# A change to a kernel

A Trainium2 kernel in Tile. Each change is traced through the code before it is run; then its result is given, and at the end why.

## The inputs

From the reference program:

~~~python
D_MODEL = 1024
BATCH = 1
SEQ = 1024
DEPTH = 1
HEAD_DIM = 64
BRANCH_WIDTH = D_MODEL // 2
A_GROUPS = ((128, 1), (512, 4), (2048, 16))
A_HEADS = BRANCH_WIDTH // HEAD_DIM
B_HEADS = BRANCH_WIDTH // HEAD_DIM
B_KV_HEADS = B_HEADS // 4
M_HEADS = 4
M_HEAD_DIM = BRANCH_WIDTH // M_HEADS
N_MEM = 256
GRID_W = 64
ROPE_THETA = 10000.0
Q_BLOCK = 128
NORM_EPS = 1e-6
NEG_INF = -1e30
N_BRANCHES = 3
A_QKV = 3 * len(A_GROUPS) * A_HEADS * HEAD_DIM
B_Q = B_HEADS * HEAD_DIM
B_KV = B_KV_HEADS * HEAD_DIM
M_Q = M_HEADS * M_HEAD_DIM
SPLIT_SIZES = (A_QKV, B_Q, B_KV, B_KV, M_Q, BRANCH_WIDTH, BRANCH_WIDTH, BRANCH_WIDTH, N_BRANCHES * D_MODEL)
IN_WIDTH = A_QKV + B_Q + 2 * B_KV + M_Q + 3 * BRANCH_WIDTH + N_BRANCHES * D_MODEL
kernel_name = 'hybrid_dilated_axial_memory_block'
_drawn_inputs = setup_inputs
def setup_inputs(seed: int = 0) -> dict:
    key = jax.random.key(seed)
    ks = jax.random.split(key, 16)
    nrm = jax.random.normal
    f32 = jnp.float32
    return {
        'x': nrm(ks[0], (BATCH, SEQ, D_MODEL), f32),
        'mem': nrm(ks[1], (BATCH, N_MEM, D_MODEL), f32),
        'g_pre': 1.0 + 0.05 * nrm(ks[2], (DEPTH, D_MODEL), f32),
        'w_in': nrm(ks[3], (DEPTH, D_MODEL, IN_WIDTH), f32) * D_MODEL ** -0.5,
        'b_merge': 0.1 * nrm(ks[4], (DEPTH, N_BRANCHES * D_MODEL), f32),
        'q_norm': 1.0 + 0.05 * nrm(ks[5], (DEPTH, HEAD_DIM), f32),
        'k_norm': 1.0 + 0.05 * nrm(ks[6], (DEPTH, HEAD_DIM), f32),
        'g_mem': 1.0 + 0.05 * nrm(ks[7], (DEPTH, D_MODEL), f32),
        'w_mem_kv': nrm(ks[8], (DEPTH, D_MODEL, 2 * M_Q), f32) * D_MODEL ** -0.5,
        'w_br_a': nrm(ks[9], (DEPTH, BRANCH_WIDTH, D_MODEL), f32) * BRANCH_WIDTH ** -0.5,
        'w_br_b': nrm(ks[10], (DEPTH, BRANCH_WIDTH, D_MODEL), f32) * BRANCH_WIDTH ** -0.5,
        'w_br_m': nrm(ks[11], (DEPTH, BRANCH_WIDTH, D_MODEL), f32) * BRANCH_WIDTH ** -0.5,
        'w_out': nrm(ks[12], (DEPTH, D_MODEL, D_MODEL), f32) * D_MODEL ** -0.5,
        'g_post': 1.0 + 0.05 * nrm(ks[13], (DEPTH, D_MODEL), f32),
    }
def setup_inputs(seed=0):
    import zlib
    import numpy as np
    out = dict(_drawn_inputs(seed))
    spreads = {}
    factors = {'q_norm': 10.486, 'k_norm': 3.782, 'g_mem': 8.0, 'w_br_a': 5.11}
    for name, (base, spread) in spreads.items():
        noise = np.random.default_rng([zlib.crc32(name.encode()), seed]).standard_normal(out[name].shape)
        drawn = base * np.exp(spread * noise) if base else spread * noise
        out[name] = __import__('jax').numpy.asarray(drawn.astype(out[name].dtype))
    for name, factor in factors.items():
        out[name] = (out[name] * factor).astype(out[name].dtype)
    return out
~~~

## The kernel

This version passes the check below. Parts that the changes do not touch are left out, as marked.

~~~python
from contextlib import ExitStack
import numpy as np
import concourse.bass as bass
import concourse.tile as tile
from concourse import mybir
from concourse._compat import with_exitstack
F32 = mybir.dt.float32
R = mybir.dt.float32r
AF = mybir.ActivationFunctionType
OP = mybir.AluOpType
AX = mybir.AxisListType
D = 1024
S = 1024
# ... lines 14 to 18 left out
C_ID, C_GP, C_GM, C_BM, C_END = 0, 130, 138, 146, 426
# ... lines 20 to 40 left out
def block(ctx: ExitStack, tc: tile.TileContext, x, xT, memT, cst, msk, bcst, tabA, gpost,
          wu, wv, wb, wmem, wbr, wout, out):
    nc = tc.nc
    V, A, G, PE = nc.vector, nc.scalar, nc.gpsimd, nc.tensor
    const = ctx.enter_context(tc.tile_pool(name="const", bufs=1))
    hp = ctx.enter_context(tc.tile_pool(name="hp", bufs=1))
    wp = ctx.enter_context(tc.tile_pool(name="wp", bufs=2))
# ... lines 48 to 51 left out
    bank = {}
    def phase_psum(name, s2=0, s1=0, t=0, o=0):
        assert 2 * s2 + s1 + t + o <= 6
        bank["n"] = (s2, s1, t, o)
        bank["i"] = 0
        bank["pool"] = tc.tile_pool(name=name, bufs=1, space=bass.MemoryType.PSUM, reuse_waits="tile")
        bank["p"] = bank["pool"].__enter__()
    def end_psum():
        bank["pool"].__exit__(None, None, None)
    def pss():
        return bank["p"].tile([P, 2, 512], F32, name="sc", tag="s2", bufs=bank["n"][0])
    def pss1():
        return bank["p"].tile([P, 512], F32, name="s1", tag="s1", bufs=bank["n"][1])
    def pst():
        bank["i"] += 1
        return bank["p"].tile([P, 4, 128], F32, name="tr", tag="t", bufs=bank["n"][2])
    def pso():
        return bank["p"].tile([P, 512], F32, name="ov", tag="o", bufs=bank["n"][3])
    phase_psum("ps_m", s1=3, t=2, o=1)
    cs = const.tile([P, C_END], F32, name="cs")
    nc.sync.dma_start(cs, cst)
    ident = cs[:, C_ID:C_ID + 128]
# ... lines 74 to 83 left out
    def split(dst_h, dst_l, src):
        A.activation(dst_h, src, AF.Copy)
        V.tensor_tensor(dst_l, src, dst_h.bitcast(F32), op=OP.subtract)
    extra = []
    def load_w(src, n=1024):
# ... lines 89 to 94 left out
        split(wh[:, :n], wl[:, :n], raw[:, :n])
# ... lines 96 to 98 left out
    def passes(out_ps, terms):
        n = len(terms)
        for i, (a, b) in enumerate(terms):
            PE.matmul(out_ps, a, b, start=i == 0, stop=i == n - 1)
# ... lines 103 to 108 left out
    ctx.enter_context(tc.manual_schedule(engines={mybir.EngineType.PE}))
    hh = [hp.tile([P, S], R, name=f"hh{k}") for k in range(8)]
    hl = [hp.tile([P, S], R, name=f"hl{k}") for k in range(8)]
    def dense(w, half, dst):
        wh, wl = w
        t = slice(half * 512, half * 512 + 512)
        for k in range(8):
            PE.matmul(dst, wh[:, k, :], hh[k][:, t], start=k == 0, stop=False)
            yield 216
            PE.matmul(dst, wh[:, k, :], hl[k][:, t], start=False, stop=False)
            yield 216
            PE.matmul(dst, wl[:, k, :], hh[k][:, t], start=False, stop=k == 7)
# ... lines 121 to 196 left out
    startp, st = pool("start")
# ... lines 198 to 206 left out
    xk = [st.tile([P, S], F32, name=f"xk{k}") for k in range(8)]
    acc = st.tile([P, S], F32, name="acc")
    def cols_of(col, acc, n):
        p = pst()
        for T in range(n):
            PE.transpose(p[:, T, :], acc[:, T * 128:T * 128 + 128], ident)
        V.tensor_reduce(col, p[:, :n], axis=AX.X, op=OP.add)
    def rows_of(col, n):
        p = pst()
        for T in range(n):
            PE.transpose(p[:, T, :], col[:, T:T + 1].to_broadcast([P, 128]), ident)
        return p[:, :n].rearrange("p a b -> p (a b)")
    def x_tile(k):
        g = cs[:, C_GP + k:C_GP + k + 1]
        for e in range(2):
            t = slice(e * 512, e * 512 + 512)
# ... lines 223 to 236 left out
    def load_wb(c0):
        raws, th, tl = fetch_wb(c0)
        for i in range(2):
            nc.sync.dma_start(raws[i], wb[:, 4 * i:4 * i + 4, c0:c0 + 256])
            split(th[:, 4 * i:4 * i + 4], tl[:, 4 * i:4 * i + 4], raws[i])
        return th, tl
    def proj_tok(w, T, dst):
        th, tl = w
        t = slice(T * 128, T * 128 + 128)
        for k in range(8):
            PE.matmul(dst, hh[k][:, t], th[:, k], start=k == 0, stop=False)
            yield 109
            PE.matmul(dst, hl[k][:, t], th[:, k], start=False, stop=False)
            yield 109
            PE.matmul(dst, hh[k][:, t], tl[:, k], start=False, stop=k == 7)
            yield 109
    def qk_norm_rope(p, nh, T, Ct, St, post, dst):
# ... lines 254 to 266 left out
        for j in range(2):
            a, b = slice(32 * j, 32 * j + 32), slice(32 - 32 * j, 64 - 32 * j)
# ... lines 269 to 271 left out
    kt = []
    def k_norm(p, T):
        n = (slice(None), slice(T, T + 2))
        t1, t2 = kt[0][:, T // 2], kt[1][:, T // 2]
        A.activation(t2, p, AF.Square)
        ss = st.tile([P, 2, 2], F32, name="kss", bufs=4)
# ... lines 278 to 283 left out
        for j in range(2):
            a, b = slice(32 * j, 32 * j + 32), slice(32 - 32 * j, 64 - 32 * j)
# ... lines 286 to 288 left out
    late = []
    def kv_out(n, kn):
        tp = pst()
        for t in range(2):
            PE.transpose(tp[:, t, :], kn[:, t].rearrange("p a b -> p (a b)"), ident)
        kd = KS[:, :, n * 256:n * 256 + 256]
        for kv in range(2):
            src = tp[kv * 64:kv * 64 + 64, 0:2, :].rearrange("p t q -> p (t q)")
# ... lines 297 to 300 left out
    def kv_proj():
        banks = [pss1(), pss1(), pss1(), pso()]
        th, tl = wkv
        for k in range(8):
            if k == 7:
                rstd_cols()
            for T in range(NT):
                dst = banks[T // 2][:, T % 2 * 256:T % 2 * 256 + 256]
                t = slice(T * 128, T * 128 + 128)
                for i, (a, b) in enumerate([(hh[k][:, t], th[:, k]), (hl[k][:, t], th[:, k]), (hh[k][:, t], tl[:, k])]):
                    PE.matmul(dst, a, b, start=k == 0 and T % 2 == 0 and i == 0, stop=k == 7 and T % 2 == 1 and i == 2)
# ... lines 312 to 320 left out
    def mem_prep(c):
        mh.append(st.tile([P, 4, 256], R, name=f"mh{c}", tag=f"xk{2 + c}"))
        mlo.append(st.tile([P, 4, 256], R, name=f"ml{c}", tag=f"xk{4 + c}"))
# ... lines 324 to 327 left out
    def mem_sq(c):
        if c == 0:
            mm.extend(st.tile([P, 256], F32, name=f"macc{i}") for i in range(2))
        q = st.tile([P, 4, 256], F32, name=f"msq{c}", tag="acc")
# ... lines 332 to 336 left out
    def kn_mult(n):
        t1, ss = part[n]
        kn = st.tile([P, 2, 2, 64], F32, name="kn", bufs=4)
# ... lines 340 to 346 left out
    def kv_gen(banks):
        def src(n):
            return banks[n].rearrange("q (t h d) -> q t h d", t=2, h=4)[:, :, 0:2], 2 * n
        for i in range(2):
            kt.append(st.tile([P, 4, 2, 2, 64], F32, name=f"kt{i}", tag=f"xk{6 + i}"))
# ... lines 352 to 366 left out
        for T in range(NT):
# ... lines 368 to 374 left out
    def split_wkv(i):
        split(wkv[0][:, 2 * i:2 * i + 2], wkv[1][:, 2 * i:2 * i + 2], raws[i // 2][:, i % 2 * 2:i % 2 * 2 + 2])
    for k in range(8):
        if k % 2 == 0:
            load_wkv(k // 2)
        for e in range(2 if k == 0 else 1):
            t = slice(e * 512, e * 512 + 512) if k == 0 else slice(0, S)
            nc.sync.dma_start(xk[k][:, t], xT[k, :, t])
    bt = st.tile([P, 1024], F32, name="bt")
# ... lines 384 to 388 left out
    for nm in ("Ck", "Sk", "Cq", "Sq"):
        tabs[nm] = (st if nm[1] == "k" else mb).tile([P, NT, 64], F32, name=nm)
# ... lines 391 to 403 left out
    fp["p"] = st
# ... lines 405 to 408 left out
    for c in range(2):
        t = st.tile([P, 4, 256], F32, name=f"mt{c}", tag=f"xk{c}")
# ... lines 411 to 414 left out
    for n in range(3, -1, -1):
        late.append(lambda n=n: kv_out(n, kns[n]))
# ... lines 417 to 421 left out
    def mem_norm_a():
        mm.append(st.tile([P, 2], F32, name="col"))
# ... lines 424 to 426 left out
    def mem_norm_b():
        mm.append(st.tile([P, 256], F32, name="mbc"))
        V.tensor_copy(mm[3], rows_of(mm[2], 2))
    def kv_prep(u):
        raw = wp.tile([P, 1024], F32, name="wr", bufs=WR)
        nc.sync.dma_start(raw, wmem[u])
        wh = wp.tile([P, 1024], R, name="wh")
        wl = wp.tile([P, 1024], R, name="wl")
        A.activation(wh, raw, AF.Copy)
        V.tensor_tensor(wl, raw, wh.bitcast(F32), op=OP.subtract)
        return wh.rearrange("p (k f) -> p k f", k=8), wl.rearrange("p (k f) -> p k f", k=8)
    def kv_evac(u, p):
        t = st.tile([P, 256], F32, name="kvt", bufs=2)
        V.scalar_tensor_tensor(t, p[:, 0:256], -M_SCALE if u < 4 else 1.0, mm[3], op0=OP.mult, op1=OP.mult)
        if u < 4:
            split(kmh[:, u], kml[:, u], t)
        else:
            def tail():
                tp = pst()
                for j in range(2):
                    PE.transpose(tp[:, j, :], t[:, j * 128:j * 128 + 128], ident)
                split(vmh[:, :, u - 4, :], vml[:, :, u - 4, :], tp[:, 0:2, :])
            late.append(tail)
    def add_kv(u):
        def gen(w):
            wh, wl = w
            p = psd()
            for k in range(8):
                if u == 0 and k == MN_A:
                    mem_norm_a()
                if u == 0 and k == MN_B:
                    mem_norm_b()
                for i, (a, b) in enumerate([(wh[:, k, :], mh[k // 4][:, k % 4]), (wh[:, k, :], mlo[k // 4][:, k % 4]), (wl[:, k, :], mh[k // 4][:, k % 4])]):
                    PE.matmul(p[:, 0:256], a, b, start=k == 0 and i == 0, stop=k == 7 and i == 2)
                    yield 109
                if u and k == KV_K and late:
                    late.pop()()
            kv_evac(u, p)
        queue.append((lambda: kv_prep(u), gen, 24 * 109.0))
    MQ = {}
    def mq_unit(h):
        def evac(half, p):
            if half == 0:
                MQ[h] = (mt_.tile([P, S], R, name="mqh", bufs=1), mt_.tile([P, S], R, name="mql", bufs=1))
            qh, ql = MQ[h]
            t = slice(half * 512, half * 512 + 512)
            split(qh[:, t], ql[:, t], p)
            if late:
                late.pop()()
        add_unit(wu[U_MQ + h], evac)
    for u in range(8):
        add_kv(u)
    mq_unit(0)
    weave(8)
    close(startp)
    qp, ql_ = pool("qn")
    QN = [ql_.tile([P, 8, 64], F32, name=f"qn{T}") for T in range(NT)]
    mtp, mt_ = pool("mt")
    fp["p"] = mt_
    def m_att(h):
        qh, ql = MQ[h]
        for _ in range(4):
            yield 250
        st = {}
        def scores(n):
            sv = pss1().rearrange("p (t k) -> p t k", t=2)
            nm = mt_.tile([P, 2], F32, name="mnm", bufs=3)
            l = mt_.tile([P, 2], F32, name="mls", bufs=3)
            pm = mt_.tile([P, 2, 256], F32, name="pm", bufs=2)
            for j in range(2):
                t = slice((2 * n + j) * 128, (2 * n + j) * 128 + 128)
                passes(sv[:, j], [(qh[:, t], kmh[:, h]), (qh[:, t], kml[:, h]), (ql[:, t], kmh[:, h])])
            V.tensor_reduce(nm, sv, axis=AX.X, op=OP.min)
            V.tensor_tensor(nm, nm, rcol[:, 2 * n:2 * n + 2], op=OP.mult)
            for j in range(2):
                A.activation(pm[:, j], sv[:, j], AF.Exp, scale=nrcol[:, 2 * n + j:2 * n + j + 1], bias=nm[:, j:j + 1],
                             accum_out=l[:, j:j + 1])
            rl = mt_.tile([P, 2], F32, name="mrl", bufs=4)
            V.reciprocal(rl, l)
            for j in range(2):
                fp["mv"] = V.tensor_scalar(pm[:, j], pm[:, j], rl[:, j:j + 1], None, op0=OP.mult)
            st[n] = pm
        def trans(n):
            pm = st[n]
            tp = pst().rearrange("p (k t) q -> p k t q", k=2)
            for kt in range(2):
                for j in range(2):
                    PE.transpose(tp[:, kt, j, :], pm[:, j, kt * 128:kt * 128 + 128], ident)
            ph = mt_.tile([P, 2, 256], R, name="mph", bufs=2)
            pl = mt_.tile([P, 2, 256], R, name="mpl", bufs=2)
            split(ph, pl, tp.rearrange("p k t q -> p k (t q)"))
            st[n] = (ph, pl)
        def pv(n):
            ph, pl = st.pop(n)
            o = pso()
            terms = []
            for kt in range(2):
                terms += [(vmh[:, kt, h], ph[:, kt]), (vmh[:, kt, h], pl[:, kt]), (vml[:, kt, h], ph[:, kt])]
            passes(o[:, 0:256], terms)
            om = mt_.tile([P, 256], F32, name="om", bufs=2)
            A.activation(om, o[:, 0:256], AF.Copy)
            nc.sync.dma_start(od[2, h, :, n * 256:n * 256 + 256], om)
        for n in range(7):
            if n < 4:
                scores(n)
            yield 654
            if 0 <= n - 2 < 4:
                trans(n - 2)
            yield 436
            if 0 <= n - 3 < 4:
                pv(n - 3)
            yield 654
    M_COST = 1000.0 + 7 * (654 * 2 + 436.0)
    def out_block(k):
        d = {}
        def load():
            d["w"] = [mt_.tile([P, 2, 512], F32, name=f"ow{j}") for j in range(2)]
            for j in range(2):
                nc.sync.dma_start(d["w"][j].rearrange("p a b -> p (a b)"), wout[k + 4 * j])
            (d["B11"], d["B12"]), (d["B21"], d["B22"]) = [[t[:, 0], t[:, 1]] for t in d["w"]]
        def keep(nm):
            nc.sync.dma_start(wod[("B11", "B21", "T1", "T2").index(nm), k], d[nm])
        def keep_split(nm):
            t = mt_.tile([P, 1024], R, name="os")
            split(t[:, 0:512], t[:, 512:1024], d[nm])
            nc.sync.dma_start(wos[("B22", "T3", "T4").index(nm), k], t.bitcast(F32))
        def sub(nm, x, y):
            d[nm] = d["B12"] if nm == "T1" else mt_.tile([P, 512], F32, name="od", bufs=2)
            V.tensor_tensor(d[nm], d[x], d[y], op=OP.subtract)
            if nm in ("T1", "T2"):
                keep(nm)
        pieces = [lambda: [keep("B11"), keep("B21")], lambda: sub("T3", "B22", "B12"), lambda: keep_split("T3"),
                  lambda: sub("T1", "B12", "B11"), lambda: sub("T2", "B22", "T1"), lambda: sub("T4", "B21", "T2"),
                  lambda: keep_split("T4"), lambda: keep_split("B22")]
        gap = [lambda: None]
        def tied(x):
            with tc.issue_after(fp["mv"].ins):
                x()
        return [load] + gap * 33 + [f for x in pieces for f in [lambda x=x: tied(x)] + gap]
    for k in range(4):
        pend.extend(out_block(k))
    queue.append((lambda: load_wb(0), lambda w: b_q(0, w), PROJ))
    mq_unit(1)
    queue.append((lambda: load_wb(256), lambda w: b_q(1, w), PROJ))
    mq_unit(2)
    mq_unit(3)
    add_gate(2, 2)
    early[len(queue)] = lambda: load_w(wu[U_G + 11])
    weave(1)
    weave(2, m_att(0), M_COST, 1.2)
    weave(2, m_att(1), M_COST, 1.2)
    weave(1, m_att(2), M_COST, 1.0)
    weave(1, m_att(3), M_COST, 1.0)
    while pend:
        pend.pop(0)()
    close(mtp)
    close(mbp)
    close(mlp)
    end_psum()
    phase_psum("ps_b", s1=2, t=3, o=1)
    def first_values():
        hl_ = []
        for i in range(2):
            raw = wp.tile([P, 1024], F32, name="wr", bufs=WR)
            nc.sync.dma_start(raw.rearrange("p (k f) -> p k f", k=2), wv[VG[1], :, 2 * i:2 * i + 2])
            hl_ += [(raw[:, half[j]], wp.tile([P, 1024], R, name=("wh", "wl")[j])) for j in range(2)]
        for raw, t in hl_:
            split(t[:, half[0]], t[:, half[1]], raw)
        return [t for _, t in hl_]
    half = [slice(0, 512), slice(512, 1024)]
    with tc.tile_pool(name="ba", bufs=1, reuse_waits="tile") as ba:
        fp["p"] = ba
        QQ = {}
        def q_prep(T):
            if T:
                QQ[T] = (ba.tile([P, 8, 128], R, name="QH", bufs=2), ba.tile([P, 8, 128], R, name="QL", bufs=2))
            QH, QL = [v.rearrange("p (j e) q -> p e j q", e=2) for v in QQ[T]]
            tp = pst()
            for j in range(4):
                PE.transpose(tp[:, j, :], QN[T][:, 2 * j:2 * j + 2].rearrange("p a b -> p (a b)"), ident)
            for e in range(2):
                a, b = slice(e * 64, e * 64 + 64), slice(64 - e * 64, 128 - e * 64)
                A.activation(QH[a, e], tp[a], AF.Copy)
                fp["copy"] = A.activation(QH[b, e], tp[a], AF.Copy)
            for e in range(2):
                a = slice(e * 64, e * 64 + 64)
                V.tensor_tensor(QL[0:64, e], tp[a], QH[a, e].bitcast(F32), op=OP.subtract)
        KB = ba.tile([P, 2, S], R, name="KB")
        QQ[0] = (ba.tile([P, 8, 128], R, name="QH", bufs=2), ba.tile([P, 8, 128], R, name="QL", bufs=2))
        lh = ba.tile([P, 512], R, name="blh")
        ll = ba.tile([P, 512], R, name="bll")
        lsum = [ba.tile([P, 512], F32, name=f"bl{i}") for i in range(2)]
        one = ba.tile([P, 1], R, name="one")
        nmt = [ba.tile([P, 68], F32, name=f"bnm{i}") for i in range(2)]
        def b_const():
            with tc.issue_after(fp["copy"].ins):
                A.activation(KB[64:68], ones[64:68, :, None].to_broadcast([4, 2, S]), AF.Copy, scale=-1.0)
            with tc.issue_after(fp["last"].ins):
                V.tensor_copy(KB[0:64], KS[0:64].bitcast(F32))
            G.tensor_copy(one, ones)
            for t in nmt:
                V.memset(t, 0.0)
        def token_block(k):
            x1, x2 = [ba.tile([P, S], F32, name=f"tx{j}", bufs=1) for j in range(2)]
            for j, t in enumerate((x1, x2)):
                nc.sync.dma_start(t, xT[k + 4 * j])
                A.activation(t, t, AF.Copy, scale=cs[:, C_GP + k + 4 * j:C_GP + k + 4 * j + 1])
            (b11, b12), (b21, b22) = [[t[:, h] for h in half] for t in (x1, x2)]
            T = [ba.tile([P, 512], F32, name=f"tb{j}", bufs=1) for j in range(4)]
            def sub(j, x, y):
                def fn():
                    V.tensor_tensor(T[j], x, y, op=OP.subtract)
                    nc.sync.dma_start(tsd[j, k], T[j])
                return fn
            return [sub(0, b12, b11), sub(2, b22, b12), sub(1, b22, T[0]), sub(3, b21, T[1])]
        MT = {}
        def memory_load(k):
            if k % 2 == 0:
                t = [ba.tile([P, S], F32, name=f"tx{j}", bufs=1) for j in range(2)]
                MT[k] = [[x[:, h] for h in half] for x in t]
            else:
                t = [ba.tile([P, 512], F32, name=f"tb{j}", bufs=1) for j in range(4)]
                MT[k] = [t[0:2], t[2:4]]
            for src, dst in zip((od, g2d), MT[k]):
                for j in range(2):
                    nc.sync.dma_start(dst[j], src[2, k, :, half[j]])
        def memory_gate(k, j):
            o, g = [x[j] for x in MT[k]]
            with tc.issue_after(fp["last" if k < 2 else "shift"].ins):
                V.scalar_tensor_tensor(o, o, 0.5, g, op0=OP.mult, op1=OP.mult)
            nc.sync.dma_start(od[2, k, :, half[j]], o)
        MEMORY = {108: (0,), 110: (1,), 115: (0, 0), 117: (0, 1), 119: (1, 0), 121: (1, 1), 122: (2,), 124: (3,),
                  139: (2, 0), 140: (2, 1), 142: (3, 0), 143: (3, 1)}
        def b_att():
            st = {}
            blocks = []
            def row_max(i, x):
                T, kv = divmod(i, 2)
                j, c = divmod(x, 2)
                if x == 0:
                    st[i] = dict(n=ba.tile([P, 4, 2], F32, name="bn2", bufs=2))
                QH, _ = QQ[T]
                s = pst().rearrange("p a b -> p (a b)")
                PE.matmul(s, QH[:, kv * 4 + j], KS[:, kv, c * 512:c * 512 + 512], start=True, stop=True)
                fp["last"] = V.tensor_reduce(st[i]["n"][:, j, c:c + 1], s, axis=AX.X, op=OP.min)
                if x == 7:
                    V.tensor_reduce(nmt[i % 2][:, 64:68], st[i]["n"], axis=AX.X, op=OP.min)
            def shift(i):
                T, kv = divmod(i, 2)
                tp = pst()
                PE.transpose(tp[0:68, 0, :], nmt[i % 2], ident)
                fp["shift"] = V.tensor_tensor(QQ[T][1][64:68, 4 * kv:4 * kv + 4], tp[64:68, 0:1, :].to_broadcast([4, 4, 128]),
                                ident[64:68, 64:68, None].to_broadcast([4, 4, 128]), op=OP.mult)
            def scores(i, kt):
                T, kv = divmod(i, 2)
                d = st[i]
                QH, QL = QQ[T]
                s = pss1()
                t, h = slice(kt * 128, kt * 128 + 128), slice(4 * kv, 4 * kv + 4)
                PE.matmul(s, KS[:, kv, t], QH[:, h], start=True, stop=False)
                PE.matmul(s, KB[0:68, kv, t], QL[0:68, h], start=False, stop=True)
                pp = ba.tile([P, 512], F32, name="bp", bufs=BP)
                A.activation(pp, s, AF.Exp, scale=-1.0)
                if kt == 1:
                    G.tensor_tensor(lsum[i % 2], d[0], pp, op=OP.add)
                elif kt > 1:
                    G.tensor_tensor(lsum[i % 2], lsum[i % 2], pp, op=OP.add)
                d[kt] = pp
            def pv(i):
                T, kv = divmod(i, 2)
                d = st[i]
                o = pso()
                for kt in range(NT):
                    e = kt % 2
                    PE.matmul(o[e * 64:e * 64 + 64], VS[:, kt, kv], d.pop(kt), start=kt < 2, stop=kt >= NT - 2)
# ... lines 702 to 704 left out
                split(lh, ll, lsum[i % 2])
            def final(i):
                T, kv = divmod(i, 2)
                d = st.pop(i)
                lt = pst().rearrange("p a b -> p (a b)")[0:1]
# ... lines 710 to 773 left out
    end_psum()
    phase_psum("ps_v", s1=6)
# ... lines 776 to 798 left out
    VR.update(S3=VR["A21"], S4=VR["A12"])
# ... lines 800 to 813 left out
    def split_at(i, k):
# ... lines 815 to 819 left out
        split(*parts_of(SB[i, k]), VR[an][:, k])
        if bn[0] == "T":
            h, l = parts_of(TB_[i, k])
            split(h, l, l.bitcast(F32))
    def tokens_at(i, k, j):
        bn = PRODUCTS[i][1]
        c = slice(j * 128, j * 128 + 128)
# ... lines 827 to 834 left out
    def v_store(r, g, T, src, late):
        A.activation(r, src, AF.Copy, scale=rcol[:, T:T + 1])
        (nc.sync if late else nc.scalar).dma_start(vdr[g, :, T * 128:T * 128 + 128].rearrange("p t f -> t p f"),
# ... lines 838 to 883 left out
    def kt_split(nm, k):
        h, l = parts_of(KT[nm, k])
        split(h, l, l.bitcast(F32))
# ... lines 887 to 909 left out
    def k_own(n):
# ... lines 911 to 913 left out
        split(h, l, KR[n, 0])
# ... lines 915 to 917 left out
    def k_block(n, nm):
        t = vb.tile([P, 1024], R, name=("vS10", "vS11", "vS20", "vS21")[next(s_turn) % 4])
        split(*parts_of(t), k_part(n, 3) if nm == "A22" else SF[{"S1": 0, "S2": 1, "S3": 2, "S4": 1}[nm]])
# ... lines 921 to 998 left out
    def v3_split(nm):
        h, l = wslot(0), wslot(1)
        split(h, l, V3[nm])
# ... lines 1002 to 1012 left out
    half_cols = [slice(0, 256), slice(256, 512)]
# ... lines 1014 to 1035 left out
    for n in range(28):
# ... lines 1037 to 1039 left out
        for j in range(4):
            (bh, bl), w = tokens_at(i, k, j), SB[i, k]
            wh_, wl_ = parts_of(w)
            for q, (a, b) in enumerate(((bh, wh_), (bl, wh_), (bh, wl_))):
                PE.matmul(now[j], a, b, start=k == 0 and q == 0, stop=k == 3 and q == 2)
# ... lines 1045 to 1083 left out
    for n in range(28):
# ... lines 1085 to 1090 left out
        for j in range(4):
            c = slice(j * 128, j * 128 + 128)
            for q, (a, b) in enumerate(((bh[:, c], wh_[:, k]), (bl[:, c], wh_[:, k]), (bh[:, c], wl_[:, k]))):
                PE.matmul(now[j // 2][:, half_cols[j % 2]], a, b, start=k == 0 and j % 2 == 0 and q == 0,
# ... lines 1095 to 1120 left out
    def pair_product(n, an):
        more = an in ("S2", "S3", "A22") or an == "S4" and n < last
# ... lines 1123 to 1126 left out
        for k in range(4):
            bh, bl = k_tokens(TOKENS[an], k)
            for q, (a, b) in enumerate(((ah[:, k], bh), (ah[:, k], bl), (al[:, k], bh))):
                PE.matmul(BANK[n, c], a, b, start=k == 0 and q == 0 and not more, stop=k == 3 and q == 2,
# ... lines 1131 to 1146 left out
    def op_split(t, k):
        split(hh[k][:, t], hl[k][:, t], OPM[t, k])
# ... lines 1149 to 1274 left out
    end_psum()
    phase_psum("ps_a", s1=2, t=4)
    cbp, cb = pool("cb", "right")
    aap, aa = pool("aa")
    with ExitStack():
# ... lines 1280 to 1290 left out
        def pickers():
            i96 = ident[0:96, 0:96]
# ... lines 1293 to 1301 left out
        def item(p_, g):
            blocks = key_blocks(g)
            d, st, raws = {}, {}, {}
            full = [i for i, b in enumerate(blocks) if b[1] == 128]
            part = [i for i, b in enumerate(blocks) if b[1] == 64]
            place = {b: (vfull, i + i // 2 * 2 if g == 1 else i) for i, b in enumerate(full)}
            place.update({b: (vpart, i if g == 1 else 4 * i) for i, b in enumerate(part)})
            def values(x):
                v = vdr[g, p_]
                if g == 2:
                    vv = v.rearrange("(u r) f -> u r f", r=16)
                    for h in range(2):
                        hs = slice(h * 64, h * 64 + 64)
                        nc.sync.dma_start(vfull[hs, 4 * x:4 * x + 4].rearrange("p b z d -> p (b z) d"),
                                          vv[:, 8 * x:8 * x + 8, hs])
                    return
                if g == 0:
                    b0, b1 = (0, 4) if x == 0 else (4, 7)
                    nc.sync.dma_start(vfull[:, b0:b1].rearrange("p b h d -> p b (h d)"),
                                      v[64 + 128 * b0:64 + 128 * b1].rearrange("(b q) f -> q b f", q=128))
                else:
                    nc.sync.dma_start(vfull[:, 4 * x:4 * x + 2].rearrange("p b h d -> p b (h d)"),
                                      v.rearrange("(u r) f -> u r f", r=4)[64:192, 2 * x:2 * x + 2])
                for z in range(2):
                    zs, f = slice(z * 64, z * 64 + 64), slice(z * 64, z * 64 + 64)
                    if g == 0:
                        nc.sync.dma_start(vpart[zs, 4 * x, z], v[960 * x:960 * x + 64, f])
                    else:
                        for e in range(2):
                            nc.sync.dma_start(vpart[zs, 4 * x + e:4 * x + 4:2, z], v[768 * e:768 * e + 256].rearrange(
                                "(q r) f -> q r f", r=4)[:, 2 * x:2 * x + 2, f])
            def blocks_of(T):
                lo, hi, _ = window(g, T)
                return [(i, c - lo, m) for i, (c, m) in enumerate(blocks) if lo <= c < hi]
            def turned(T, h):
                lo, hi, _ = window(g, T)
                return hi - lo == 192 and (h == 0) == (blocks_of(T)[0][2] == 64)
            def spans(T, h):
                lo, hi, _ = window(g, T)
                if not turned(T, h):
                    return [(lo, hi, 0)]
                return [(lo + 64, hi, 0), (lo, lo + 64, 128)] if h == 0 else [(lo, lo + 128, 64), (lo + 128, hi, 0)]
            def scores(b):
                if b == 0:
                    d["ops"] = OPS.pop((p_, g))
                    d["sts"] = c3[:, 2] if (p_, g) == (3, 2) else cb.tile([P, 2, 2, NT], F32, name="sts", bufs=2)
                qa, ka = d["ops"]["q"], d["ops"]["k"]
                banks = [pss1(), pss1()]
                for j in range(2):
                    T = 2 * b + j
                    lo, hi, _ = window(g, T)
                    n = hi - lo
                    raws[T] = [x[:, j * 256:j * 256 + n] for x in banks]
                    if g == 2:
                        for z in range(2):
                            for h in range(2):
                                hs, zs = [slice(i * 64, i * 64 + 64) for i in (h, z)]
                                t = slice(T * 128 + z * 64, T * 128 + z * 64 + 64)
                                PE.matmul(raws[T][h][zs], qa[hs, t], ka[hs, t], start=True, stop=True)
                        continue
                    for r in range(2):
                        for h in range(2):
                            if r < len(spans(T, h)):
                                k0, k1, c = spans(T, h)[r]
                                hs = slice(h * 64, h * 64 + 64)
                                PE.matmul(raws[T][h][:, c:c + k1 - k0], qa[hs, T * 128:T * 128 + 128], ka[hs, k0:k1],
                                          start=True, stop=True)
            def soft(T):
                lo, hi, mo = window(g, T)
                n = hi - lo
                sts, sv = d["sts"], raws.pop(T)
                pr = aa.tile([P, 512], F32, name="pra", bufs=5)
                for h in range(2):
                    src = pr[:, h * n:h * n + n]
                    bias = sts[:, 0, h, T:T + 1]
                    m0 = 384 + 192 * h if turned(T, h) else mo
                    fp["last"] = V.tensor_tensor_reduce(src, sv[h], mask[:, m0:m0 + n], 1.0, 3.0e38, OP.add, OP.min, bias)
                    A.activation(src, src, AF.Exp, scale=-1.0, bias=bias, accum_out=sts[:, 1, h, T:T + 1])
                st[T] = pr
            def trans(T):
                lo, hi, mo = window(g, T)
                n = hi - lo
                if g == 2:
                    if T % 2:
                        tp = pst()
                        pp = aa.tile([P, 4, 128], F32, name="app", bufs=6)
                        for z in range(2):
                            PE.transpose(tp[:, z, :], st[T - 1 + z][:, 0:128], ident)
                            st[T - 1 + z] = pp[:, z]
                        return lambda: V.tensor_copy(pp[:, :2], tp[:, :2])
                    return lambda: None
                pr = st[T]
                kb = blocks_of(T)
                tp = pst()
                pp = aa.tile([P, 4, 128], F32, name="app", bufs=6)
                terms = [[], []]
                def add(slot, h, i):
                    terms[h].append((place[i], h, pp[:, slot]))
                if n == 192:
                    f, e = [[b[0] for b in kb if b[2] == m][0] for m in (128, 64)]
                    for slot, c in enumerate((0, 256, 128)):
                        PE.transpose(tp[:, slot, :], pr[:, c:c + 128], ident)
                    for h in range(2):
                        add(h, h, f)
                        add(2, h, e)
                    k = 3
                else:
                    k = 0
                    for i, c, m in kb:
                        for h in range(2):
                            PE.transpose(tp[:, k, :], pr[:, h * n + c:h * n + c + 128], ident)
                            add(k, h, i)
                            k += 1
                st[T] = terms
                return lambda: V.tensor_copy(pp[:, :k], tp[:, :k])
            def pv(b):
                if b == 0:
                    d["og"] = OG[p_, g] = cb.tile([P, S], F32, name="og", bufs=5)
                og = d["og"]
                ov = pst().rearrange("p a b -> p (a b)")
                for j in range(4):
                    terms = st.pop(4 * b + j)
                    if g == 2:
                        for z in range(2):
                            for h in range(2):
                                hs, zs = [slice(i * 64, i * 64 + 64) for i in (h, z)]
                                PE.matmul(ov[hs, j * 128 + z * 64:j * 128 + z * 64 + 64], vfull[hs, 4 * b + j, z], terms[hs, zs],
                                          start=True, stop=True)
                        continue
                    n = len(terms[0])
                    for i in range(n):
                        for h in range(2):
                            (vt, x), z, pp = terms[h][i]
                            PE.matmul(ov[h * 64:h * 64 + 64, j * 128:j * 128 + 128], vt[:, x, z], pp,
                                      start=i == 0, stop=i == n - 1)
                if g == 0:
                    dst, src = og[:, b * 512:b * 512 + 512], ov
                else:
                    r = DIL[g] // 2
                    dst = og.rearrange("p (u r) -> p r u", r=DIL[g])[:, b * r:b * r + r]
                    src = ov.rearrange("p (r u) -> p r u", r=r)
                A.activation(dst, src, AF.Copy)
            def stats():
                sts = d["sts"]
                tp = pst()
                PE.transpose(tp[0:32, 0, :], sts.rearrange("p h s t -> p (h s t)"), ident)
                sr = cb.tile([32, 128], F32, name="sr", bufs=1)
                if g == 0:
                    A.activation(sr.rearrange("p (b a) -> p b a", b=16), tp[0:32, 0, :].rearrange("p (a b) -> p b a", b=16), AF.Copy)
                elif g == 1:
                    A.activation(sr.rearrange("p (b a) -> p b a", b=4), tp[0:32, 0, :].rearrange("p (a b) -> p b a", b=4), AF.Copy)
                else:
                    A.activation(sr, tp[0:32, 0, :], AF.Copy)
                d["sr"] = sr
            def send():
                sr = d["sr"]
                dst = std[p_, g].rearrange("s h x -> (s h) x")
                if g == 0:
                    for z in range(4):
                        nc.sync.dma_start(dst[z].rearrange("(b t a) -> t b a", b=16, t=8),
                                          sr[8 * z:8 * z + 8].rearrange("p (b a) -> p b a", b=16))
                elif g == 1:
                    for z in range(4):
                        nc.sync.dma_start(dst[z].rearrange("(e t a) -> t e a", e=4, t=8),
                                          sr[8 * z:8 * z + 8].rearrange("p (e a) -> p e a", e=4))
                else:
                    nc.sync.dma_start(dst.rearrange("z (t a) -> (z t) a", t=8), sr)
            return dict(
                key=(p_, g),
                ahead=seq[p_ * 3 + g + 2] if p_ * 3 + g + 2 < len(seq) else None,
                values=values, scores=scores, soft=soft, trans=trans, pv=pv, stats=stats, send=send)
# ... lines 1473 to 1538 left out
        def combine(p_, ogs):
# ... lines 1540 to 1550 left out
            def shares():
                cpt = c["t"]
                b = pst().rearrange("p a b -> p (a b)")
# ... lines 1554 to 1609 left out
        def dl_high(k, t=slice(0, S)):
            A.activation(hh[k][:, t], DL[k][:, t], AF.Copy)
        def dl_low(k, t=slice(0, S)):
            G.tensor_tensor(hl[k][:, t], DL[k][:, t], hh[k][:, t].bitcast(F32), op=OP.subtract)
        def add_y(m):
            n, i, f = steps[m]
            def gen(_):
# ... lines 1617 to 1623 left out
                for t in half:
                    ps_ = psd()
                    wh, wl = YW[m]
                    for k in range(4):
                        gh, gl = [x[k][:, t] for x in OPER[i]]
                        for q, (a, b) in enumerate(((wh[:, k], gh), (wh[:, k], gl), (wl[:, k], gh))):
                            PE.matmul(ps_, a, b, start=k == 0 and q == 0, stop=k == 3 and q == 2)
# ... lines 1631 to 1648 left out
        def wo_split(nm, k):
            h, l = home[nm][k][:, lo], home[nm][k][:, hi]
            split(h, l, l.bitcast(F32))
        C, W3B = {}, {}
        def shares_3(T):
            if T == 0:
# ... lines 1655 to 1659 left out
                PE.transpose(C["b"][:, 0:64], rows, ident[0:64, 0:64])
# ... lines 1661 to 1677 left out
            elif T == 2:
                tp = pst()
                PE.transpose(tp[0:96, 0, :], parts.bitcast(F32).rearrange("p z c -> p (z c)"), ident)
                C["w"] = wv = cb.tile([P, S], R, name="wgt", bufs=2)
                for x in range(2):
                    t = slice(32 * x, 32 * x + 32)
                    V.tensor_tensor(wv[0:96, half[x]].rearrange("p (u t z) -> p u t z", t=NT, z=2),
                                    tp[0:96, 0, :].rearrange("p (z u) -> p u z", z=2)[:, t, None, :].to_broadcast([96, 32, NT, 2]),
# ... lines 1686 to 1690 left out
        def wide(g, x):
            while g == 2 and bank["i"] % 4 != 2 + x:
                pst()
            W3B[g, x] = pst().rearrange("p a b -> p (a b)") if g == 2 or x else pss1()
            PE.matmul(W3B[g, x], spread[:, g].rearrange("p h q -> p (h q)"), C["w"][0:96, half[x]], start=True, stop=True)
# ... lines 1696 to 1732 left out
    end_psum()
    phase_psum("ps_o", s2=3)
# ... lines 1735 to 1744 left out
    def y_part(m, ks):
        n, i, f = steps[m]
        wh, wl = YW[m]
        if m not in YP:
            YP[m] = pss()
        for h in half:
            for k in ks:
                gh, gl = [x[k][:, h] for x in OPER[i]]
                for q, (a, b) in enumerate(((wh[:, k], gh), (wh[:, k], gl), (wl[:, k], gh))):
                    PE.matmul(YP[m][:, int(h.start > 0)], a, b, start=k == 0 and q == 0, stop=k == 3 and q == 2)
# ... lines 1755 to 1761 left out
    for m in range(16, 24):
        y_part(m, range(3, 4) if m < 19 else range(4))
        if m > 16:
            y_evac(m - 1, slice(0, S), YP[m - 1].rearrange("p a b -> p (a b)"))
# ... lines 1766 to 1779 left out
    y_evac(23, slice(0, S), YP[23].rearrange("p a b -> p (a b)"))
    end_psum()
    phase_psum("ps_z", s1=6)
# ... lines 1783 to 1785 left out
    s1 = [t[:, x] for t in [wp.tile([P, 1024], F32, name="wr", bufs=WR) for _ in range(2)] for x in half]
# ... lines 1787 to 1809 left out
    def row(T, halves=None):
# ... lines 1811 to 1813 left out
        c = slice(0, S) if halves is None else halves[0]
        nc.sync.dma_start(out[T * 128:T * 128 + 128, c], XT[T][:, c])
    def z_prod(i, j):
        an, bn = ORDER[i]
        dst = BK[i, j] = psd() if i % 2 == 0 and j < 2 else pss1()
        c = slice(j * 128, j * 128 + 128)
        for e in ((0, 256), (256, 512)) if (i, j) == (6, 3) else ((0, 512),):
            for k in range(4):
                ah, al = home[an][k][:, lo][:, c], home[an][k][:, hi][:, c]
                bh, bl = [home[bn][k][:, t][:, e[0]:e[1]] for t in half]
                for q, (a, b) in enumerate(((ah, bh), (ah, bl), (al, bh))):
                    PE.matmul(dst[:, e[0]:e[1]], a, b, start=k == 0 and q == 0, stop=k == 3 and q == 2)
# ... lines 1826 to 1850 left out
    def z_side(i, k):
        (a11, a21), (a12, a22) = [[accs[x][:, t] for t in half] for x in (k, k + 4)]
        if i == 0:
            a_half("A12", k, a12)
            V.tensor_tensor(s1[k], a21, a22, op=OP.add)
            V.tensor_tensor(a21, a11, a21, op=OP.subtract)
            V.tensor_tensor(a11, s1[k], a11, op=OP.subtract)
# ... lines 1858 to 1861 left out
        elif i == 2:
            a_half("S1", k, s1[k])
# ... lines 1864 to 1902 left out
    for h in range(2):
        e = slice(h * 256, h * 256 + 256)
# ... lines 1905 to 1922 left out
    end_psum()
# ... lines 1924 to 1926 left out
WR, KV_STEP, RB_WAIT, KN_PAD = 2, 700, 1500, 2800.0
# ... lines 1928 to 2016 left out
def kernel(**inputs):
# ... lines 2018 to 2023 left out
    for n in _ORDER:
        a = np.ascontiguousarray(arr[n])
        arrays[f"in_{n}"] = a
        args.append(nc.dram_tensor(f"in_{n}", a.shape, mybir.dt.from_np(a.dtype), kind="ExternalInput").ap())
    args.append(nc.dram_tensor("out_0", (S, D), F32, kind="ExternalOutput").ap())
# ... lines 2029 to 2032 left out
~~~

## The check

Each version is built for the chip and then run in the instruction-level simulator with its race detector on. The run must end, and the outputs must be finite and agree with the reference within bounds. A version can fail by a data race, a semaphore race, a deadlock, NaN or inf, wrong values, a read of memory that it has not written, or a refusal by the build. The simulator fills memory that was never written with NaN and refuses most reads of bytes that still belong to an earlier tile. Tile gives a tile its slot at its first write; tiles of one tag take their slots in the order in which the code first writes them, while other ready work may be reordered; a deadlock over slots is found when the kernel is built.

## Change 1, to the kernel above

~~~diff
--- before.py
+++ after.py
@@ -1386,7 +1386,9 @@
                         tp = pst()
                         pp = aa.tile([P, 4, 128], F32, name="app", bufs=6)
                         for z in range(2):
-                            PE.transpose(tp[:, z, :], st[T - 1 + z][:, 0:128], ident)
+                            for r in range(2):
+                                rs = slice(r * 64, r * 64 + 64)
+                                PE.transpose(tp[:, z, rs], st[T - 1 + z][rs, 0:128], ident[rs, rs])
                             st[T - 1 + z] = pp[:, z]
                         return lambda: V.tensor_copy(pp[:, :2], tp[:, :2])
                     return lambda: None
~~~

### Trace

1. The diff has one hunk, in `trans(T)` under `g == 2`, `T % 2`.
   - The 128×128 `PE.transpose` per `z` becomes two, `r` = 0, 1, with `rs` = 0:64 and 64:128.
   - The input is `st[T - 1 + z][rs, 0:128]`, the identity is `ident[rs, rs]` and the output is `tp[:, z, rs]`.
   - It touches the "t" PSUM tile `tp`, the SBUF tiles `pra` and `cs`, and the "app" tile `pp` through the later copy. No tag, pool or semaphore is named.

2. Are the shapes legal?
   - The input is [64, 128], the identity is [64, 64], and the output is [128, 64], which equals `tp[:, z, rs]`.
   - Both SBUF operands start at partition 0 for r = 0 and at partition 64 for r = 1, which are allowed row positions and agree with each other.
   - `ident[rs, rs]` is a diagonal block of `ident = cs[:, C_ID:C_ID + 128]`, so it is a 64×64 identity for both values of r. The shape question closes here.

3. Are the values and coverage the same?
   - For T = 1, z = 0, r = 0 writes columns 0:64 of `tp[:, 0]` from rows 0:64 of `st[0]`, and r = 1 writes columns 64:128 from rows 64:128.
   - z = 1 does the same from `st[1]` into `tp[:, 1]`.
   - For T = 3 and T = 7 only the indices into `st` change.
   - Together the four outputs fill `tp[:, :2]`, which is exactly what `V.tensor_copy(pp[:, :2], tp[:, :2])` reads.
   - `st[T - 1 + z] = pp[:, z]` stays outside the `r` loop, so the second half still reads the `pra` tile. The reads are of `pr[:, 0:128]`, which `soft` writes for h = 0, 1 with n = 64 (128 columns in all, as the old line also read). Nothing unwritten is read.

4. Does a clear of the written-bits hurt? Each transpose overwrites its own columns and none adds to another's, so cleared bits lose no data. That suspicion ends on the disjoint columns 0:64, 64:128, 128:192 and 192:256.

5. Which part of the array and which bank does each write use?
   - `pst()` gives `[P, 4, 128]` in F32: 4 × 128 × 4 = 2048 bytes per partition, exactly one bank.
   - r = 0 contracts over partitions 0:64, row tile 0. r = 1 contracts over partitions 64:128, row tile 64.
   - Each output covers all 128 partitions, hence all four quadrants of that bank.
   - The issue order for T = 1 is: row tile 0 into bytes 0:256, row tile 64 into bytes 256:512, row tile 0 into bytes 512:768, row tile 64 into bytes 768:1024. All four go to the same bank and quadrants.

6. Does anything keep the first two apart?
   - Both are on the TensorE queue, with no wait on another engine between them. The Trainium skill's TensorE page says that matmuls in different row groups run concurrently, starting about 4 ns apart, though they start and finish in program order.
   - The skill's PSUM page says that different row tiles cannot access one bank at the same time, that software must order them, and that two such writes of one tiling mode into one bank × quadrant raise PSUM_COLLISION.
   - Tile leaves a same-bank pair of two TensorE instructions to queue order, and names different row tiles as the exception, each needing its own PSUM tile.
   - Here one `tp` serves both row tiles, so the pair is unordered in the sense that matters.

7. Does other code in the printed kernel already do this?
   - `scores` for g == 2 writes `raws[T][h][zs]` from row tile `hs`, but `raws[T] = [x[...] for x in banks]` gives each h its own bank.
   - The `spans` branch likewise alternates `raws[T][0]` and `raws[T][1]`.
   - `pv` for g == 2 writes `ov[hs, ...]` from row tile `hs`: one bank, but output partitions 0:64 and 64:128, so disjoint quadrants.
   - The new lines have neither separation, so the comparison does not clear them.

8. Could slots deadlock or the space grow? There is still one `pst()` and one `app` tile per odd T, released after the same copy. Neither count changes.

9. Weighing: operands, coverage and values hold. The one fault is step 5's: row tiles 0 and 64 writing one PSUM bank and the same quadrants back to back with no wait. It recurs at every odd T of every g == 2 item. The forecast is a PSUM bank conflict, reported as a data race.

Verdict before the run: it fails with a data race (chance of passing: 7 in 100).

### Result

The version failed with a data race.

~~~text
PsumBankConflict: PSUM bank conflict (core 0): PE WRITE(tr_10288) and the earlier PE WRITE(tr_10288) both use PSUM bank 6, partitions 0-31, and nothing orders them: the earlier instruction is PE instruction #5370 and engine PE is only synchronized with PE instructions through #5338. PSUM collision: two Tensor Engine matmuls from different row tiles (stationary operands at SBUF partitions 0 and 64, tiling mode 64x128) write the same PSUM bank quadrant (partitions 0-127 and 0-127) without ordering. The PE array runs different row tiles of one tiling mode concurrently; on trn2 this is NRT error 1004 (PSUM_COLLISION) at 4 or more fp32 columns per matmul and silently wrong sums at 1-2 columns.
Prior Instruction I-10290 :  PE Matmult wait:S[Activation_49]>=849 out=[dt.float32@tr_10288_set:[[512, 128], [1, 64]]] in=[dt.float32@cs_72_set:[[426, 64], [1, 64]], dt.float32@pra_10182_set:[[512, 64], [1, 128]]] start_tensor_calc=True stop_tensor_calc=True is_transpose=True tile_size=(64, 128) tile_position=(0, 0) 
Current Instruction I-10291 :  PE Matmult out=[dt.float32@tr_10288_set+64:[[512, 128], [1, 64]]] in=[dt.float32@cs_72_set+27328:[[426, 64], [1, 64]], dt.float32@pra_10182_set+32768:[[512, 64], [1, 128]]] start_tensor_calc=True stop_tensor_calc=True is_transpose=True tile_size=(64, 128) tile_position=(64, 0)  update:S[PE_49]+=2
Current Instruction Traceback:
  File 
~~~

## Trying a fix

Step 6 found this: #5370 (I-10290, row tile 0) and I-10291 (row tile 64) write tr_10288 in bank 6 across partitions 0-127, unordered. Each row tile needs its own bank; every output spans all quadrants, so a second `pst()` tile supplies it.

~~~diff
--- before.py
+++ after.py
@@ -1384,12 +1384,12 @@
                 if g == 2:
                     if T % 2:
-                        tp = pst()
+                        tp = [pst() for _ in range(2)]
                         pp = aa.tile([P, 4, 128], F32, name="app", bufs=6)
                         for z in range(2):
                             for r in range(2):
                                 rs = slice(r * 64, r * 64 + 64)
-                                PE.transpose(tp[:, z, rs], st[T - 1 + z][rs, 0:128], ident[rs, rs])
+                                PE.transpose(tp[r][:, z, rs], st[T - 1 + z][rs, 0:128], ident[rs, rs])
                             st[T - 1 + z] = pp[:, z]
-                        return lambda: V.tensor_copy(pp[:, :2], tp[:, :2])
+                        return lambda: [V.tensor_copy(pp[:, :2, r * 64:r * 64 + 64], tp[r][:, :2, r * 64:r * 64 + 64]) for r in range(2)]
                     return lambda: None
                 pr = st[T]
~~~

Two live tiles never share a bank, so row tiles 0 and 64 part; the two copies cover exactly the written halves. The new risk is the four "t" slots: each odd T holds two until its deferred copies run. Each g == 2 item adds four `pst()` calls, so its total leaves `bank["i"] % 4` as it was, and `wide` pads anyway. A slot deadlock in left-out calling code is the main doubt. Chance of passing: 82 in 100.

The patched version passed the check.

The run confirms that one PSUM tile per row tile ends the conflict, and that the doubled use of "t" slots builds without deadlock; the patched version was not run on a chip. The patch cures the fault and keeps both 64-row transposes. It gives up slot room: each odd T holds two of the four "t" slots, and one copy becomes two. No printed line elsewhere shows the same slip.

## Why change 1 failed

The rule is on the Trainium skill's PSUM page: different row tiles of one tiling mode may not write one bank × quadrant at the same time. Queue order does not separate them, because row tiles run concurrently. Before the change the full 128-row operand used no second row tile in this block.

A chip would be harmed: the message gives the error for 4 or more fp32 columns, and each write here has 64. This kernel on a chip: not run.

The trace in hindsight. Step 6 decided it: it set same-bank writes from two row tiles against the queue and found that queue order is not enough. Step 5's count holds, and so do step 7's exceptions: separate banks by `h` in `scores`, and separate output partitions in `pv`. Step 8 is wrong in one clause: only `tp` is free after the copy, since the `app` tile `pp` is written by that copy and read later by the matmuls of `pv`; its conclusion that no count changes still holds for change 1. The patched version does change a count, to two `pst()` tiles per odd T, and its run passed. The first result settles that the first pair inside one `z` is enough to fail, and the second run showed no fault behind it. Step 3's n = 64 for g == 2 cannot be read from `window`, which is left out, but `scores` bears it out: each of its matmuls gives 64 columns to a slice that is n wide.

To carry over. When a TensorE transpose or matmul is split along its contraction partitions, check that pieces from different row tiles of one tiling mode do not write the same PSUM bank and quadrant unless a wait or an explicit drain makes the earlier one complete first; disjoint columns and queue order do not separate them.
